# A change to a kernel

A Trainium2 kernel in raw Bass for eight cores. Each change is traced through the code before it is run; then its result is given, and at the end why.

## The inputs

From the reference program:

~~~python
D_MODEL = 1024
BATCH = 8
SEQ = 2048
DEPTH = 2
MIX_WIDTH = D_MODEL // 2
RET_HEADS = 4
RET_V_DIM = MIX_WIDTH // RET_HEADS
RET_QK_DIM = RET_V_DIM // 2
RET_CHUNK = 128
SC_WIDTH = MIX_WIDTH
SC_KERNEL = 3
CF_WIDTH = MIX_WIDTH
CF_KERNEL = 31
N_BRANCH = 3
D_FF = int(round(8 * D_MODEL / 3 / 256)) * 256
FFN_KERNEL = 3
ROPE_BASE = 10000.0
EPS = 1e-6
IN_SIZES = [RET_HEADS * RET_QK_DIM, RET_HEADS * RET_QK_DIM, MIX_WIDTH, MIX_WIDTH,
            SC_WIDTH, SC_WIDTH, SC_WIDTH, CF_WIDTH, CF_WIDTH, N_BRANCH * D_MODEL]
IN_WIDTH = sum(IN_SIZES)
def setup_inputs(seed: int = 0) -> dict:
    key = jax.random.key(seed)
    ks = jax.random.split(key, 20)
    f32 = jnp.float32
    def w(k, shape, fan_in):
        return jax.random.normal(k, shape, f32) * (fan_in ** -0.5)
    def gain(k, shape):
        return 1.0 + 0.02 * jax.random.normal(k, shape, f32)
    def small(k, shape):
        return 0.01 * jax.random.normal(k, shape, f32)
    L = DEPTH
    return {
        "x": jax.random.normal(ks[0], (BATCH, SEQ, D_MODEL), f32),
        "norm_mix_pre": gain(ks[1], (L, D_MODEL)),
        "norm_mix_post": gain(ks[2], (L, D_MODEL)),
        "norm_ffn_pre": gain(ks[3], (L, D_MODEL)),
        "norm_ffn_post": gain(ks[4], (L, D_MODEL)),
        "w_in": w(ks[5], (L, D_MODEL, IN_WIDTH), D_MODEL),
        "w_ret_out": w(ks[6], (L, MIX_WIDTH, D_MODEL), MIX_WIDTH),
        "sc_conv_w": w(ks[7], (L, SC_KERNEL, SC_WIDTH), SC_KERNEL),
        "w_sc_out": w(ks[8], (L, SC_WIDTH, D_MODEL), SC_WIDTH),
        "cf_conv_w": w(ks[9], (L, CF_KERNEL, CF_WIDTH), CF_KERNEL),
        "cf_conv_b": small(ks[10], (L, CF_WIDTH)),
        "cf_ln_g": gain(ks[11], (L, CF_WIDTH)),
        "cf_ln_b": small(ks[12], (L, CF_WIDTH)),
        "w_cf_out": w(ks[13], (L, CF_WIDTH, D_MODEL), CF_WIDTH),
        "w_o": w(ks[14], (L, D_MODEL, D_MODEL), D_MODEL),
        "w_up": w(ks[15], (L, D_MODEL, 2 * D_FF), D_MODEL),
        "ffn_conv_w": w(ks[16], (L, FFN_KERNEL, 2 * D_FF), FFN_KERNEL),
        "w_down": w(ks[17], (L, D_FF, D_MODEL), D_FF),
    }
~~~

## The kernel

This version passes the check below. Parts that the changes do not touch are left out, as marked.

~~~python
import numpy as np
import concourse.bass as bass
import concourse.mybir as mybir
from concourse.bass_utils import run_bass_kernel_spmd
F32 = mybir.dt.float32
BF16 = mybir.dt.bfloat16
AF = mybir.ActivationFunctionType
ALU = mybir.AluOpType
D = 1024
SEQ = 2048
NL = 2
NFF = 22
EPS = 1e-6
RING_B = 32 * 1024
LAG = {"m": 3, "f": 2}
WD_AT = (1, 2, 4, 6, 7, 9, 11, 12, 14, 16, 17)
PV_MIXPRE, PV_FFNPRE, PV_SCW, PV_CFW, PV_CFB, PV_LNG, PV_LNB, PV_FGW, PV_FVW = 0, 8, 16, 28, 156, 160, 164, 168, 234
NPV = 300
C_ID, C_DM, C_XI, C_ZS, C_GC, C_DL = 0, 128, 640, 896, 1152, 1154
NCST = 1186
def _blk(w):
    K, n = w.shape
    return np.ascontiguousarray(w.reshape(K // 128, 128, n).transpose(1, 0, 2)).reshape(128, -1)
# ... lines 24 to 77 left out
    def fm(vec, nchunk):
        return np.asarray(vec, np.float32).reshape(nchunk, 128).T
# ... lines 80 to 93 left out
def make_consts():
    cst = np.zeros((128, NCST), np.float64)
    cst[:, C_ID:C_ID + 128] = np.eye(128)
    cst[:, C_DL:C_DL + 32] = np.tile(0.5 * np.eye(32), (4, 1))
# ... lines 98 to 117 left out
class Sem:
    def __init__(self, nc, name):
        self.name = name
        self.h = nc.alloc_semaphore(name=name)
        self.n = 0
        self.at = {}
    def inc(self, key, by=1):
        self.n += by
        self.at[key] = self.n
        return by
    def note(self, key):
        self.at[key] = self.n
    def count(self, key):
        return self.at.get(key, 0)
class Sketch:
    def wait_ge(self, *a):
        return self
    def then_inc(self, *a):
        return self
    def op(self, *a, **k):
        return self
# ... lines 139 to 141 left out
    def __init__(self, e):
        self.e = e
        self.past = {}
    def wait_ge(self, sem, key):
        v = sem.count(key)
        if self.past.get(sem.name, 0) < v:
            self.past[sem.name] = v
            self.e.wait_ge(sem.h, v)
class Banks:
    def __init__(self, first):
        self.first = first
        self.at = {}
        self.reset()
    def reset(self):
        self.g = 0
        self.size = 8
        self.freed = [self.first] * 8
    def take(self, key, sem, freed_key, n=1, at=None):
        if at is None:
            if n == 2:
                self.g += self.g % 2
            at = self.g % self.size
            self.g += n
        free = self.freed[at:at + n]
        self.freed[at:at + n] = [(sem, freed_key)] * n
        self.at[key] = at
        return at, (free[0] if n == 1 else free)
def build():
    nc = bass.Bass("TRN2", target_bir_lowering=False, dynamic_dma_scratch_size=16384)
    blocks, offs, WCOLS = weight_blocks()
    x_d = nc.dram_tensor("x", [SEQ, D], F32, kind="ExternalInput").ap()
    wst_d = nc.dram_tensor("wst", [NL, 128, WCOLS], F32, kind="ExternalInput").ap()
    pv_d = nc.dram_tensor("pv", [128, NL, NPV], F32, kind="ExternalInput").ap()
    gbc_d = nc.dram_tensor("gbc", [NL, 4, 128, D], F32, kind="ExternalInput").ap()
    cst_d = nc.dram_tensor("cst", [128, NCST], F32, kind="ExternalInput").ap()
    rope_d = nc.dram_tensor("rope", [2, 128, SEQ], F32, kind="ExternalInput").ap()
    out_d = nc.dram_tensor("out", [SEQ, D], F32, kind="ExternalOutput").ap()
    X = nc.alloc_sbuf_tensor("X", [128, 8, D], F32)
    HT = nc.alloc_sbuf_tensor("HT", [128, 8, 1024], BF16)
    RING = nc.alloc_sbuf_tensor("RING", [128, RING_B // 2], BF16)
    CST = nc.alloc_sbuf_tensor("CST", [128, NCST], F32)
    PV = nc.alloc_sbuf_tensor("PVt", [128, NL, NPV], F32)
    GPOST = nc.alloc_sbuf_tensor("GPOST", [128, D], F32)
    GPRE = nc.alloc_sbuf_tensor("GPRE", [128, D], F32)
    IDB = nc.alloc_sbuf_tensor("IDB", [128, 128], BF16)
    ONEC = nc.alloc_sbuf_tensor("ONEC", [128, 128], BF16)
    RS = nc.alloc_sbuf_tensor("RS", [128, NL, 2, 128], F32)
    RB = nc.alloc_sbuf_tensor("RB", [128, NL, 2, 256], BF16)
    PH = nc.alloc_sbuf_tensor("PH", [128, NL, 4, 2], BF16)
    GH = nc.alloc_sbuf_tensor("GH", [128, NL, 4, 30], BF16)
    FH = nc.alloc_sbuf_tensor("FH", [128, NL, 2, NFF, 2], F32)
    HC = nc.alloc_sbuf_tensor("HC", [128, 2, NFF, 2], F32)
    HCT = nc.alloc_sbuf_tensor("HCT", [128, 2, NFF], F32)
    SM = nc.alloc_sbuf_tensor("SMALL", [128, 64], F32)
    NRM = nc.alloc_sbuf_tensor("NRM", [128, 4, 8], F32)
    HALF = nc.alloc_sbuf_tensor("HALF", [128, 4], F32)
    PS = nc.alloc_psum_tensor("PS", [128, 8, 512], F32)
    ARENA = nc.alloc_sbuf_tensor("arena", [128, 105 * 512], BF16)
    def place(kb, shape, dtype):
        n = int(np.prod(shape))
        o = int(kb * 512)
        a = ARENA[:, o:o + n * (2 if dtype == F32 else 1)]
        if dtype == F32:
            a = a.bitcast(F32)
        if len(shape) == 1:
            return a
        if len(shape) == 2:
            return a.rearrange("p (a b) -> p a b", a=shape[0])
        return a.rearrange("p (a b c) -> p a b c", a=shape[0], b=shape[1])
    ART, AST, ACFT = place(0, [4, 1024], BF16), place(8, [4, 1024], BF16), place(16, [4, 1024], BF16)
    QT, KT, QXT = place(24, [2, 1024], BF16), place(28, [2, 1024], BF16), place(32, [2, 1024], BF16)
    ROPE = [place(66, [2, 512], F32), place(36, [2, 512], F32)]
    T1, T2 = [place(40 + 2 * i, [512], F32) for i in range(2)], [place(44 + 2 * i, [512], F32) for i in range(2)]
    CX, SB = [place(48 + 2 * i, [512], F32) for i in range(2)], [place(48 + 2 * i, [512], F32) for i in range(2)]
    VB, SG = [place(52 + i, [512], BF16) for i in range(2)], [place(54 + i, [512], BF16) for i in range(2)]
    KZ, SMK = [place(56 + i, [256], BF16) for i in range(2)], [place(58 + i, [512], BF16) for i in range(2)]
    ON, AA = [place(60 + 2 * i, [512], F32) for i in range(2)], [place(64 + i, [512], BF16) for i in range(2)]
    PJ, BJ = [place(66 + 3 * i, [1026], BF16) for i in range(2)], [place(72 + 2 * i, [1024], BF16) for i in range(2)]
    DGS = [place(76 + i, [3, 128], BF16) for i in range(2)]
    G, CB = place(78, [4, 1056], BF16), [place(24 + 2 * j, [1024], BF16) for j in range(4)]
    CSQ = [place(kb, [1024], BF16) for kb in (36, 38, 32, 34)]
    SH = [place(kb, [4, 1052], BF16) for kb in (88, 96.25, 66, 8)]
    WT = place(40, [4, 32, 32], BF16)
    MU, RSTD, LNT = place(88, [1024], F32), place(92, [1024], F32), [place(96 + 4 * i, [1024], F32) for i in range(2)]
    MT = place(24, [8, 1024], BF16)
    SGM = [place(40 + 2 * i, [512], F32) for i in range(3)]
    MM_, TM = [place(46 + 2 * i, [512], F32) for i in range(2)], [place(50 + 2 * i, [512], F32) for i in range(2)]
    WD, ACTT = place(0, [NFF, 1024], BF16), place(44, [NFF, 1024], BF16)
    ACC = [[place(88 + 8 * i + 4 * gv, [1024], F32) for gv in range(2)] for i in range(2)]
    PN = {"f": [place(76 + 4 * i, [1024], F32) for i in range(2)], "m": [place(88 + 4 * i, [1024], F32) for i in range(2)]}
    HN = {"f": [place(84 + 2 * i, [1024], BF16) for i in range(2)], "m": [place(96 + 2 * i, [1024], BF16) for i in range(2)]}
    SQ = {"f": [place(72 + 2 * i, [1024], BF16) for i in range(2)], "m": [place(100 + 2 * i, [1024], BF16) for i in range(2)]}
# ... lines 234 to 236 left out
    NS = 4
# ... lines 238 to 241 left out
    for i, (s, name) in enumerate(stream):
        size = 2 * offs[name][1] * offs[name][2]
        if top + size > RING_B:
            top = 0
        lies.append((top, top + size))
        over.append(max([j for j in range(i) if lies[j][0] < top + size and lies[j][1] > top], default=-1))
        top += size
    def ring(s, name):
        lo, hi = lies[block_no[(s, name)]]
        return RING[:, lo // 2:hi // 2].rearrange("p (k n) -> p k n", n=offs[name][2])
    def before(s, i):
        return (s, i - 1) if i > 0 else (s - 2, 7)
    with nc.cleanup_on_exit():
# ... lines 255 to 260 left out
        sh_in = [Sem(nc, "sh_in%d" % i) for i in range(4)]
        pre_mm, qk_mm, ret_mm, sc_mm = Sem(nc, "pre_mm"), Sem(nc, "qk_mm"), Sem(nc, "ret_mm"), Sem(nc, "sc_mm")
        cf_mm, ln_mm, mrg_mm, y_mm, up_mm = Sem(nc, "cf_mm"), Sem(nc, "ln_mm"), Sem(nc, "mrg_mm"), Sem(nc, "y_mm"), Sem(nc, "up_mm")
        pre_act, ret_act, sc_act, cf_act = Sem(nc, "pre_act"), Sem(nc, "ret_act"), Sem(nc, "sc_act"), Sem(nc, "cf_act")
        ln_pool, ln_act, mrg_act, post_act, up_act = Sem(nc, "ln_pool"), Sem(nc, "ln_act"), Sem(nc, "mrg_act"), Sem(nc, "post_act"), Sem(nc, "up_act")
        cst_dve = Sem(nc, "cst_dve")
        pre_dve, qk_dve, ret_dve, sc_dve = Sem(nc, "pre_dve"), Sem(nc, "qk_dve"), Sem(nc, "ret_dve"), Sem(nc, "sc_dve")
# ... lines 268 to 270 left out
        sems = [cst_in, pv_in, wd_in, gpost_in, gpre_in, *x_in, *rope_in, *ring_in, *out_sent, *sh_in,
                pre_mm, qk_mm, ret_mm, sc_mm, cf_mm, ln_mm, mrg_mm, y_mm, up_mm,
                pre_act, ret_act, sc_act, cf_act, ln_act, mrg_act, post_act, up_act,
                cst_dve, pre_dve, qk_dve, ret_dve, sc_dve, cf_dve, ln_dve, mrg_dve, post_dve, up_dve,
                pre_pool, post_pool, ret_pool, up_pool, ln_pool]
        banks = Banks((cst_in, "none"))
        def bank(key):
            return PS[:, banks.at[key], :]
        def pair(key):
            b = banks.at[key]
            return PS[:, b:b + 2, :].rearrange("p a b -> p (a b)")
        def bank_b(key):
            return PS[:, banks.at[key], :].bitcast(BF16)[:, 0:512]
        def bank_w(key):
            return PS[:, banks.at[key], :].bitcast(BF16)
        HS = [0, 2, 1, 3]
        def tensor_prog(pe):
            def block_ready(s, name):
                i = block_no[(s, name)]
                pe.wait_ge(ring_in[i % 8], i)
            def ht_ready(s, sub, t):
                pe.wait_ge(pre_act, (s, sub, t, "ht"))
            def transposes(s, sub, t, spare=None):
                k = (s, sub, t)
                if spare is None:
                    b, free = banks.take(("tr",) + k, pre_act, k + ("ht",))
                    pe.wait_ge(*free)
                else:
                    banks.at[("tr",) + k] = spare
                pe.wait_ge(pre_dve, k + ("hn",))
                for kc in range(8):
                    tr = pe.e.transpose(out=bank_w(("tr",) + k)[:, kc * 128:(kc + 1) * 128], in_=HN[sub][t % 2][:, kc * 128:(kc + 1) * 128],
                                        identity=IDB[:])
                tr.then_inc(pre_mm.h, pre_mm.inc(k))
            def late_transposes(s, sub, lag):
                for t in range(8 - lag, 8):
                    transposes(s, sub, t)
            def qk(s):
                for pt in range(2):
                    for which in ("q", "k"):
                        W = ring(s, which)
                        block_ready(s, which)
                        ht_ready(s, "m", pt * 4 + 3)
                        for c in range(2):
                            for half in range(2):
                                key = (s, which, pt, c, half)
                                b, free = banks.take(("qk",) + key, qk_dve, key)
                                pe.wait_ge(*free)
                                for kc in range(8):
# ... lines 320 to 326 left out
            def ret_front(s, i):
# ... lines 328 to 333 left out
                ht_ready(s, "m", i)
                b, free = banks.take(("v",) + k, ret_act, k + ("v",))
                pe.wait_ge(*free)
                for kc in range(8):
                    t = pe.e.matmul(PS[:, b, :], lhsT=HT[:, kc, tok], rhs=Wv[:, kc, :], start=kc == 0, stop=kc == 7)
                t.then_inc(ret_mm.h, ret_mm.inc(k + ("v",)))
                block_ready(s, "g")
                b, free = banks.take(("g",) + k, ret_act, k + ("g",))
                pe.wait_ge(*free)
                for kc in range(8):
                    t = pe.e.matmul(PS[:, b, :], lhsT=HT[:, kc, tok], rhs=Wg[:, kc, :], start=kc == 0, stop=kc == 7)
                t.then_inc(ret_mm.h, ret_mm.inc(k + ("g",)))
                b, free = banks.take(("kt",) + k, ret_dve, k + ("kz",))
                pe.wait_ge(*free)
                pe.wait_ge(qk_dve, (s, "rope", "k", i // 4, 1))
# ... lines 349 to 351 left out
                for ab in range(2):
                    b, free = banks.take(("s%d" % ab,) + k, ret_dve, k + ("sm%d" % ab,))
                    pe.wait_ge(*free)
                for h in range(4):
# ... lines 356 to 360 left out
            def ret_out(s, i):
# ... lines 362 to 365 left out
                for ab in range(2):
                    b, free = banks.take(("o%d" % ab,) + k, ret_act, k + ("on",), at=6 + ab)
                    pe.wait_ge(*free)
                pe.wait_ge(ret_act, k + ("v",))
# ... lines 370 to 382 left out
                if n < 15:
                    b, free = banks.take(("kv",) + k, ret_dve, k + ("rs",))
                    pe.wait_ge(*free)
                    pe.wait_ge(ret_dve, k + ("kz",))
# ... lines 387 to 390 left out
            def ret_tail(s, i):
                k = (s, i)
                b, free = banks.take(("at",) + k, ret_act, k + ("art",))
                pe.wait_ge(*free)
                pe.wait_ge(ret_dve, k + ("aa",))
                for k4 in range(4):
                    t = pe.e.transpose(out=bank_b(("at",) + k)[:, k4 * 128:(k4 + 1) * 128],
                                       in_=AA[i % 2][:, k4 * 128:(k4 + 1) * 128], identity=IDB[:])
                t.then_inc(ret_mm.h, ret_mm.inc(k + ("at",)))
# ... lines 400 to 418 left out
            def sc_front(s, j):
                W = ring(s, "sc%d" % j)
                block_ready(s, "sc%d" % j)
                for pt in range(2):
                    for c in range(3):
                        key = (s, j, pt, c)
                        b, free = banks.take(("sc",) + key, sc_dve if c == 2 else sc_act, key)
                        pe.wait_ge(*free)
                        for kc in range(8):
# ... lines 428 to 431 left out
            def sc_tail(s, j):
                for pt in range(2):
                    key = (s, j, pt, "u")
                    b, free = banks.take(("sc",) + key, sc_dve, key)
                    pe.wait_ge(*free)
                    pe.wait_ge(sc_dve, (s, j, 1, 2))
                    for t3 in range(3):
                        t = pe.e.matmul(PS[:, b, :], lhsT=DGS[j % 2][:, t3, :], rhs=PJ[j % 2][:, pt * 512 + t3:pt * 512 + t3 + 512],
                                        start=t3 == 0, stop=t3 == 2)
                    t.then_inc(sc_mm.h, sc_mm.inc(key))
            def sc(s):
                sc_front(s, 0)
                for j in range(4):
                    if j < 3:
                        sc_front(s, j + 1)
                    sc_tail(s, j)
                sc_mm.note(("end", s))
            def cf_front(s, j, pt):
                W = ring(s, "cf%d" % j)
                block_ready(s, "cf%d" % j)
                for c in range(2):
                    key = (s, j, pt, c)
                    b, free = banks.take(("cf",) + key, cf_dve, (s, j, pt))
                    if c == 1:
                        banks.freed[b] = (cf_act, key)
                    pe.wait_ge(*free)
                    for kc in range(8):
                        t = pe.e.matmul(PS[:, b, :], lhsT=W[:, kc, c * 128:(c + 1) * 128],
                                        rhs=HT[:, kc, pt * 512:(pt + 1) * 512], start=kc == 0, stop=kc == 7)
                    t.then_inc(cf_mm.h, cf_mm.inc(key))
                if pt == 1:
                    cf_mm.note(("block", block_no[(s, "cf%d" % j)]))
            def cf_conv(s, j):
                for pt in range(2):
                    key = (s, j, pt, "u")
                    b, free = banks.take(("cf",) + key, cf_act, (s, j, pt, "csq"))
                    pe.wait_ge(*free)
                    pe.wait_ge(sh_in[j], s)
                    pe.wait_ge(cf_dve, (s, "wt"))
                    for p in range(8):
                        for c in range(4):
                            t = pe.e.matmul(PS[c * 32:(c + 1) * 32, b, :], lhsT=WT[:, j, c * 8 + p, :],
                                            rhs=SH[j][:, c, pt * 512 + 4 * p:pt * 512 + 4 * p + 512], start=p == 0, stop=p == 7)
                    t.then_inc(cf_mm.h, cf_mm.inc(key))
            def ln(s):
                for what, src in (("m", CB), ("e2", CSQ)):
                    key = (s, what)
                    b, free = banks.take(("ln",) + key, ln_act if what == "m" else ln_dve, (s, "msq") if what == "m" else (s, "var"), 2)
                    for f in free:
                        pe.wait_ge(*f)
                    for pt in range(2):
                        pe.wait_ge(cf_act, (s, 3, pt, "csq"))
                        for j in range(4):
                            t = pe.e.matmul(PS[:, b + pt, :], lhsT=ONEC[:], rhs=src[j][:, pt * 512:(pt + 1) * 512], start=j == 0, stop=j == 3)
                    t.then_inc(ln_mm.h, ln_mm.inc(key))
            def merge(s):
                AB = [ART, AST, ACFT]
                for f in range(8):
                    W = ring(s, "gb%d" % f)
                    Wg = W[:, 0, 0:3072].rearrange("p (k n) -> p k n", n=384)
                    Wb = W[:, 0, 3072:4608].rearrange("p (k n) -> p k n", n=384)
                    block_ready(s, "gb%d" % f)
                    for pt in range(2):
                        sl = slice(pt * 512, (pt + 1) * 512)
                        for br in range(3):
                            key = (s, f, pt, br)
                            b, free = banks.take(("mg",) + key, mrg_act, key)
                            pe.wait_ge(*free)
                            for kc in range(8):
                                t = pe.e.matmul(PS[:, b, :], lhsT=Wg[:, kc, br * 128:(br + 1) * 128], rhs=HT[:, kc, sl],
                                                start=kc == 0, stop=kc == 7)
                            t.then_inc(mrg_mm.h, mrg_mm.inc(key + ("g",)))
                            b, free = banks.take(("my",) + key, mrg_dve, key)
                            pe.wait_ge(*free)
                            if br == 0:
                                pe.wait_ge(ret_act, (s, 7, "art"))
                            elif br == 1:
                                pe.wait_ge(sc_dve, (s, 3, 1, "u"))
                            else:
                                pe.wait_ge(ln_act, (s, "c", 3))
                            for k4 in range(4):
                                t = pe.e.matmul(PS[:, b, :], lhsT=Wb[:, k4, br * 128:(br + 1) * 128], rhs=AB[br][:, k4, sl],
                                                start=k4 == 0, stop=k4 == 3)
                            t.then_inc(mrg_mm.h, mrg_mm.inc(key + ("y",)))
                    mrg_mm.note(("block", block_no[(s, "gb%d" % f)]))
            def wo(s):
                for t in range(8):
                    k = (s, "f", t)
                    pe.wait_ge(mrg_dve, (s, 7, t // 4, 2, "mt"))
                    b, free = banks.take(("y",) + k, post_dve, k + ("t",), 2)
                    for f in free:
                        pe.wait_ge(*f)
                    for h in range(2):
                        Wo = ring(s, "wo%d" % h)
                        block_ready(s, "wo%d" % h)
                        for kc in range(8):
                            y = pe.e.matmul(PS[:, b + h, :], lhsT=MT[:, kc, t * 128:(t + 1) * 128], rhs=Wo[:, kc, :],
                                            start=kc == 0, stop=kc == 7)
                    y.then_inc(y_mm.h, y_mm.inc(k))
                    if t >= LAG["m"]:
                        transposes(s, "f", t - LAG["m"])
                for h in range(2):
                    y_mm.note(("block", block_no[(s, "wo%d" % h)]))
            def up(s):
                def take(j):
                    at = []
                    for gv in range(2):
                        b, free = banks.take(("up", s, j, gv), up_dve, (s, j, gv), 2)
                        for f in free:
                            pe.wait_ge(*f)
                        at.append(b)
                    return at
                def half(at, j, gv, pt):
                    W = ring(s, "up%d" % j)
                    for kc in range(8):
                        u = pe.e.matmul(PS[:, at[gv] + pt, :], lhsT=W[:, kc, gv * 128:(gv + 1) * 128],
                                        rhs=HT[:, kc, pt * 512:(pt + 1) * 512], start=kc == 0, stop=kc == 7)
                    if pt == 1:
                        u.then_inc(up_mm.h, up_mm.inc((s, j, gv)))
                        if gv == 1:
                            up_mm.note(("block", block_no[(s, "up%d" % j)]))
                at = [take(0), take(1)]
                spare = [at[1][0] + 1, at[1][1] + 1, at[1][0] + 1]
                late = list(range(8 - LAG["m"], 8))
                ht_ready(s, "f", 3)
                block_ready(s, "up0")
                half(at[0], 0, 0, 0)
                half(at[0], 0, 1, 0)
                transposes(s, "f", late[0], spare[0])
                block_ready(s, "up1")
                half(at[1], 1, 0, 0)
                transposes(s, "f", late[1], spare[1])
                half(at[1], 1, 1, 0)
                ht_ready(s, "f", late[0])
                transposes(s, "f", late[2], spare[2])
                ht_ready(s, "f", 7)
                for j in range(2):
                    for gv in range(2):
                        half(at[j], j, gv, 1)
                for j in range(2, NFF):
                    block_ready(s, "up%d" % j)
                    at = take(j)
                    for gv in range(2):
                        for pt in range(2):
                            half(at, j, gv, pt)
            def down(s):
                for t in range(8):
                    k = (s + 1, "m", t)
                    b, free = banks.take(("y",) + k, post_dve, k + ("t",), 2)
                    for f in free:
                        pe.wait_ge(*f)
                    if t == 0:
                        order = [(h, kc) for h in range(2) for kc in range(NFF - 1)] + [(0, NFF - 1), (1, NFF - 1)]
                    else:
                        order = [(h, kc) for h in range(2) for kc in range(NFF)]
                    pe.wait_ge(wd_in, (s, 10))
                    for h, kc in order:
                        pe.wait_ge(up_pool, (s, max(kc, NFF - 2)))
                        y = pe.e.matmul(PS[:, b + h, :], lhsT=ACTT[:, kc, t * 128:(t + 1) * 128], rhs=WD[:, kc, h * 512:(h + 1) * 512],
                                        start=kc == 0, stop=kc == NFF - 1)
                    y.then_inc(y_mm.h, y_mm.inc(k))
                    if s + 1 < NS and t >= LAG["f"]:
                        transposes(s + 1, "m", t - LAG["f"])
                y_mm.note(("down", s))
            pe.wait_ge(cst_dve, "idb")
            for t in range(8 - LAG["f"]):
                transposes(0, "m", t)
            for s in range(NS):
                qk(s)
                ret(s)
                ln(s)
                sc(s)
                merge(s)
                wo(s)
                up(s)
                down(s)
        def scalar_prog(act):
            def square_y(k):
                t = k[2]
                act.wait_ge(y_mm, k)
                act.wait_ge(post_act, (k[0], k[1], t - 2))
                act.e.activation(out=SQ[k[1]][t % 2], in_=pair(("y",) + k), func=AF.Square, scale=1.0 / 32.0,
                                 accum_out=NRM[:, 0, t:t + 1]).then_inc(post_act.h, post_act.inc(k))
            def square_x(k):
                s, sub, t = k
                if s in (0, 2) and sub == "m":
                    act.wait_ge(x_in[t], s)
                else:
                    act.wait_ge(post_dve, k + ("x",))
                act.wait_ge(pre_mm, (s, sub, t - 2))
                act.e.activation(out=HN[sub][t % 2], in_=X[:, t, :], func=AF.Square, scale=1.0 / 32.0,
                                 accum_out=NRM[:, 2, t:t + 1]).then_inc(pre_act.h, pre_act.inc(k + ("ss",)))
            def evict(k):
                s, sub, t = k
                act.wait_ge(pre_mm, k)
                act.e.activation(out=HT[:, :, t * 128:(t + 1) * 128], in_=bank_w(("tr",) + k).rearrange("p (a b) -> p a b", b=128),
                                 func=AF.Copy).then_inc(pre_act.h, pre_act.inc(k + ("ht",)))
            def boundary(s, sub, lag):
                for t in range(8):
                    square_y((s, sub, t))
                    if s < NS:
                        if t >= 1:
                            square_x((s, sub, t - 1))
                        if t >= lag:
                            evict((s, sub, t - lag))
                if s < NS:
                    square_x((s, sub, 7))
                    for t in range(8 - lag, 8):
                        evict((s, sub, t))
            def ret_front(s, i):
                k = (s, i)
                act.wait_ge(ret_mm, k + ("v",))
                act.wait_ge(ret_mm, (s, i - 2, "kv"))
                act.e.activation(out=VB[i % 2], in_=bank(("v",) + k), func=AF.Copy).then_inc(ret_act.h, ret_act.inc(k + ("v",)))
                act.wait_ge(ret_mm, k + ("g",))
                act.wait_ge(ret_dve, (s, i - 2, "aa"))
                act.e.activation(out=SG[i % 2], in_=bank(("g",) + k), func=AF.Silu).then_inc(ret_act.h, ret_act.inc(k + ("g",)))
            def ret_norm(s, i):
                k = (s, i)
                act.wait_ge(ret_dve, k + ("nmr",))
                for h in range(4):
                    a = act.e.activation(out=ON[i % 2][:, h * 128:(h + 1) * 128],
                                         in_=bank(("o%d" % (h // 2),) + k)[:, (h % 2) * 128:(h % 2) * 128 + 128],
                                         func=AF.Identity, scale=SM[:, 4 + h:5 + h], bias=SM[:, 12 + h:13 + h])
                a.then_inc(ret_act.h, ret_act.inc(k + ("on",)))
            def ret_tail(s, i):
                k = (s, i)
                act.wait_ge(ret_mm, k + ("at",))
                act.e.activation(out=ART[:, :, i * 128:(i + 1) * 128], in_=bank_b(("at",) + k).rearrange("p (k n) -> p k n", n=128),
                                 func=AF.Copy).then_inc(ret_act.h, ret_act.inc(k + ("art",)))
            def sc_front(s, j):
                for pt in range(2):
                    key = (s, j, pt)
                    act.wait_ge(sc_mm, key + (0,))
                    act.wait_ge(sc_dve, (s, j - 2, pt, "u"))
                    act.e.activation(out=BJ[j % 2][:, pt * 512:(pt + 1) * 512], in_=bank(("sc",) + key + (0,)), func=AF.Copy
                                     ).then_inc(sc_act.h, sc_act.inc(key + (0,)))
                    act.wait_ge(sc_mm, key + (1,))
                    act.wait_ge(sc_dve, (s, j - 1, pt, 2))
                    act.e.activation(out=CX[pt], in_=bank(("sc",) + key + (1,)), func=AF.Copy
                                     ).then_inc(sc_act.h, sc_act.inc(key + (1,)))
            def cf_front(s, j, pt):
                key = (s, j, pt, 1)
                act.wait_ge(cf_mm, key)
                if j > 0:
                    act.wait_ge(cf_dve, (s, j - 1, pt))
                act.e.activation(out=SB[pt], in_=bank(("cf",) + key), func=AF.Tanh, scale=0.5).then_inc(cf_act.h, cf_act.inc(key))
            def cf_conv(s, j):
                l = s % 2
                bias = PV[:, l, PV_CFB + j:PV_CFB + j + 1]
                for pt in range(2):
                    key = (s, j, pt)
                    sl = slice(pt * 512, (pt + 1) * 512)
                    act.wait_ge(cf_mm, key + ("u",))
                    act.e.activation(out=CB[j][:, sl], in_=bank(("cf",) + key + ("u",)), func=AF.Identity, bias=bias
                                     ).then_inc(cf_act.h, cf_act.inc(key + ("cb",)))
                    act.e.activation(out=CSQ[j][:, sl], in_=bank(("cf",) + key + ("u",)), func=AF.Square, bias=bias
                                     ).then_inc(cf_act.h, cf_act.inc(key + ("csq",)))
            def ln_mean(s):
                act.wait_ge(ln_mm, (s, "m"))
                act.e.activation(out=MU, in_=pair(("ln", s, "m")), func=AF.Copy).then_inc(ln_act.h, ln_act.inc((s, "mu")))
                act.e.activation(out=RSTD, in_=pair(("ln", s, "m")), func=AF.Square).then_inc(ln_act.h, ln_act.inc((s, "msq")))
            def ln_root(s):
                act.wait_ge(ln_dve, (s, "var"))
                act.e.activation(out=RSTD, in_=RSTD, func=AF.Ln).then_inc(ln_act.h, ln_act.inc((s, "log")))
                act.wait_ge(ln_act, (s, "log"))
                act.e.activation(out=RSTD, in_=RSTD, func=AF.Exp, scale=-0.5).then_inc(ln_act.h, ln_act.inc((s, "rstd")))
            def ln_silu(s, j):
                l = s % 2
                act.wait_ge(ln_pool, (s, j))
                act.e.activation(out=ACFT[:, j, :], in_=LNT[j % 2], func=AF.Silu, scale=PV[:, l, PV_LNG + j:PV_LNG + j + 1],
                                 bias=PV[:, l, PV_LNB + j:PV_LNB + j + 1]).then_inc(ln_act.h, ln_act.inc((s, "c", j)))
            def merge(s):
                for f in range(8):
                    for pt in range(2):
                        for br in range(3):
                            key = (s, f, pt, br)
                            act.wait_ge(mrg_mm, key + ("g",))
                            act.wait_ge(mrg_dve, (s,) + ((f, 0, br) if pt else (f - 1, 1, br)))
                            act.e.activation(out=SGM[br], in_=bank(("mg",) + key), func=AF.Tanh, scale=0.5).then_inc(mrg_act.h, mrg_act.inc(key))
            def up(s):
                l, hf = s % 2, s // 2
                for j in range(NFF):
                    for gv, col in ((0, PV_FGW), (1, PV_FVW)):
                        key = (s, j, gv)
                        act.wait_ge(up_mm, key)
                        act.wait_ge(up_pool, (s, j - 2))
                        c = col + j * 3 + 2
                        a = act.e.activation(out=ACC[j % 2][gv], in_=pair(("up",) + key), func=AF.Copy, scale=PV[:, l, c:c + 1])
                        if hf == 0:
                            a = act.e.activation(out=FH[:, l, gv, j, :], in_=pair(("up",) + key)[:, 1022:1024], func=AF.Copy)
                        a.then_inc(up_act.h, up_act.inc(key))
                    act.wait_ge(up_dve, (s, j, 0))
                    act.e.activation(out=ACC[j % 2][0], in_=ACC[j % 2][0], func=AF.Silu).then_inc(up_act.h, up_act.inc((s, j, "s")))
            for t in range(8):
                square_x((0, "m", t))
                if t >= 1:
                    evict((0, "m", t - 1))
            evict((0, "m", 7))
            act.wait_ge(pv_in, "pv")
            for s in range(NS):
                cf_front(s, 0, 0)
                for i in range(8):
                    ret_front(s, i)
                    if i >= 1:
                        ret_norm(s, i - 1)
                    if i < 7:
                        cf_front(s, (i + 1) // 2, (i + 1) % 2)
                    else:
                        cf_conv(s, 0)
                    if i >= 1:
                        ret_tail(s, i - 1)
                cf_conv(s, 1)
                ret_norm(s, 7)
                cf_conv(s, 2)
                ret_tail(s, 7)
                cf_conv(s, 3)
                ln_mean(s)
                sc_front(s, 0)
                ln_root(s)
                for j in range(4):
                    if j < 3:
                        sc_front(s, j + 1)
                    ln_silu(s, j)
                merge(s)
                boundary(s, "f", LAG["m"])
                up(s)
                boundary(s + 1, "m", LAG["f"])
        def vector_prog(dve):
            def post_gain(k):
                s, sub, t = k
                dve.wait_ge(gpost_in, (s, sub))
                dve.wait_ge(y_mm, k)
                dve.wait_ge(post_act, k)
                dve.e.tensor_tensor(out=PN[sub][t % 2], in0=pair(("y",) + k), in1=GPOST[:], op=ALU.mult
                                    ).then_inc(post_dve.h, post_dve.inc(k + ("t",)))
            def post_add(k):
                s, sub, t = k
                dve.wait_ge(post_pool, k)
                dve.wait_ge(post_dve, k + ("t",))
                dve.e.scalar_tensor_tensor(out=X[:, t, :], in0=PN[sub][t % 2], scalar=NRM[:, 1, t:t + 1], in1=X[:, t, :],
                                           op0=ALU.mult, op1=ALU.add).then_inc(post_dve.h, post_dve.inc(k + ("x",)))
            def pre(k):
                s, sub, t = k
                dve.wait_ge(pre_pool, k)
                dve.wait_ge(gpre_in, (s, sub))
                dve.e.scalar_tensor_tensor(out=HN[sub][t % 2], in0=X[:, t, :], scalar=NRM[:, 3, t:t + 1], in1=GPRE[:],
                                           op0=ALU.mult, op1=ALU.mult).then_inc(pre_dve.h, pre_dve.inc(k + ("hn",)))
            def boundary(s, sub):
                for t in range(8):
                    post_gain((s, sub, t))
                    post_add((s, sub, t))
                    if s < NS and t >= 1:
                        pre((s, sub, t - 1))
                if s < NS:
                    pre((s, sub, 7))
            def qk(s):
                for pt in range(2):
                    dve.wait_ge(rope_in[pt], s)
                    rp = ROPE[pt]
                    for which in ("q", "k"):
                        dst = QT if which == "q" else KT
                        for c in range(2):
                            key = (s, which, pt, c)
                            dve.wait_ge(qk_mm, key + (0,))
                            dve.e.tensor_tensor(out=T1[c], in0=bank(("qk",) + key + (0,)), in1=rp[:, 0, :], op=ALU.mult
                                                ).then_inc(qk_dve.h, qk_dve.inc(key + (0,)))
                            dve.wait_ge(qk_mm, key + (1,))
                            dve.e.tensor_tensor(out=T2[c], in0=bank(("qk",) + key + (1,)), in1=rp[:, 1, :], op=ALU.mult
                                                ).then_inc(qk_dve.h, qk_dve.inc(key + (1,)))
                            dve.wait_ge(qk_dve, key + (1,))
                            dve.e.tensor_tensor(out=dst[:, c, pt * 512:(pt + 1) * 512], in0=T1[c], in1=T2[c], op=ALU.add
                                                ).then_inc(qk_dve.h, qk_dve.inc((s, "rope", which, pt, c)))
                            if which == "q":
                                dve.wait_ge(qk_dve, (s, "rope", which, pt, c))
                                for r4 in range(4):
                                    cs = slice(pt * 512 + r4 * 128, pt * 512 + (r4 + 1) * 128)
                                    t = dve.e.tensor_tensor(out=QXT[:, c, cs], in0=QT[:, c, cs],
                                                            in1=CST[:, C_XI + c * 128:C_XI + (c + 1) * 128], op=ALU.mult)
                                t.then_inc(qk_dve.h, qk_dve.inc((s, "qx", pt)))
            def ret_front(s, i):
                l, hf = s % 2, s // 2
                n = hf * 8 + i
                k = (s, i)
                dve.wait_ge(ret_mm, k + ("kt",))
                dve.wait_ge(ret_mm, (s, i - 2, "kv"))
                dve.e.tensor_tensor(out=KZ[i % 2], in0=bank_b(("kt",) + k)[:, 0:256], in1=zsfull, op=ALU.mult
                                    ).then_inc(ret_dve.h, ret_dve.inc(k + ("kz",)))
                dve.wait_ge(ret_mm, k + ("s",))
                dve.wait_ge(ret_mm, (s, i - 2, "o"))
                for ab in range(2):
                    dve.e.tensor_tensor(out=SMK[i % 2][:, ab * 256:(ab + 1) * 256], in0=bank(("s%d" % ab,) + k)[:, 0:256],
                                        in1=dmask[:, ab * 256:(ab + 1) * 256], op=ALU.mult
                                        ).then_inc(ret_dve.h, ret_dve.inc(k + ("sm%d" % ab,)))
            def ret_state(s, i):
                l, hf = s % 2, s // 2
                n = hf * 8 + i
                k = (s, i)
                if n < 15:
                    dve.wait_ge(ret_mm, k + ("kv",))
                    if i == 0:
                        dve.wait_ge(ret_dve, ("state", s))
                    else:
                        dve.wait_ge(ret_dve, (s, i - 1, "rb"))
                    for p in range(2):
                        for jj in range(2):
                            rows = slice(jj * 64, (jj + 1) * 64)
                            t = dve.e.scalar_tensor_tensor(
                                out=RS[rows, l, p, :], in0=RS[rows, l, p, :], scalar=CST[rows, C_GC + p:C_GC + p + 1],
                                in1=bank(("kv",) + k)[rows, p * 256 + jj * 128:p * 256 + (jj + 1) * 128], op0=ALU.mult, op1=ALU.add)
                    t.then_inc(ret_dve.h, ret_dve.inc(k + ("rs",)))
                    dve.wait_ge(ret_dve, k + ("rs",))
                    dve.wait_ge(ret_mm, k + ("o",))
                    for jj in range(2):
                        rows = slice(jj * 64, (jj + 1) * 64)
                        t = dve.e.tensor_copy(out=RB[rows, l, :, jj * 128:(jj + 1) * 128], in_=RS[rows, l])
                    t.then_inc(ret_dve.h, ret_dve.inc(k + ("rb",)))
                dve.wait_ge(ret_mm, k + ("o",))
                dve.wait_ge(ret_act, (s, i - 1, "on"))
                for h in range(4):
                    t = dve.e.bn_stats(out=SM[:, 40 + h * 6:46 + h * 6],
                                       in_=bank(("o%d" % (h // 2),) + k)[:, (h % 2) * 128:(h % 2) * 128 + 128])
                t.then_inc(ret_dve.h, ret_dve.inc(k + ("bst",)))
                dve.wait_ge(ret_dve, k + ("bst",))
                for h in range(4):
                    t = dve.e.bn_aggr(out=SM[:, 20 + h * 2:22 + h * 2], in_=SM[:, 40 + h * 6:46 + h * 6])
                t.then_inc(ret_dve.h, ret_dve.inc(k + ("mv",)))
            def ret_norm(s, i):
                k = (s, i)
                mv3 = SM[:, 20:28].rearrange("p (h t) -> p h t", t=2)
                dve.wait_ge(ret_dve, k + ("mv",))
                dve.wait_ge(ret_pool, k + ("rstd",))
                dve.e.scalar_tensor_tensor(out=SM[:, 12:16], in0=mv3[:, :, 0], scalar=-1.0, in1=SM[:, 4:8], op0=ALU.mult, op1=ALU.mult
                                           ).then_inc(ret_dve.h, ret_dve.inc(k + ("nmr",)))
                dve.wait_ge(ret_act, k + ("on",))
                dve.wait_ge(ret_act, k + ("g",))
                dve.wait_ge(ret_mm, (s, i - 2, "at"))
                dve.e.tensor_tensor(out=AA[i % 2], in0=ON[i % 2], in1=SG[i % 2], op=ALU.mult).then_inc(ret_dve.h, ret_dve.inc(k + ("aa",)))
            def sc_front(s, j):
                l, hf = s % 2, s // 2
                P = PJ[j % 2]
                dve.wait_ge(sc_mm, (s, j - 2, 1, "u"))
                if hf == 0:
                    dve.e.memset(P[:, 0:2], 0.0).then_inc(sc_dve.h, sc_dve.inc((s, j, "h")))
                else:
                    dve.wait_ge(sc_dve, (s - 2, j, "ph"))
                    dve.e.tensor_copy(out=P[:, 0:2], in_=PH[:, l, j, :]).then_inc(sc_dve.h, sc_dve.inc((s, j, "h")))
# ... lines 879 to 889 left out
            def sc_tail(s, j):
                for pt in range(2):
                    key = (s, j, pt)
                    dve.wait_ge(sc_mm, key + ("u",))
                    dve.wait_ge(sc_act, key + (0,))
                    dve.e.tensor_tensor(out=AST[:, j, pt * 512:(pt + 1) * 512], in0=bank(("sc",) + key + ("u",)),
                                        in1=BJ[j % 2][:, pt * 512:(pt + 1) * 512], op=ALU.mult
                                        ).then_inc(sc_dve.h, sc_dve.inc(key + ("u",)))
            def cf_taps(s):
                l = s % 2
                dve.wait_ge(cf_mm, (s - 1, 3, 1, "u"))
                dve.wait_ge(qk_dve, (s, "rope", "k", 1, 1))
                for j in range(4):
                    w = PV[:, l, PV_CFW + j * 32:PV_CFW + (j + 1) * 32]
                    t = dve.e.tensor_tensor(out=WT[:, j], in0=CST[:, C_DL:C_DL + 32].unsqueeze(1).to_broadcast([128, 32, 32]),
                                            in1=w.unsqueeze(2).to_broadcast([128, 32, 32]), op=ALU.mult)
                t.then_inc(cf_dve.h, cf_dve.inc((s, "wt")))
# ... lines 907 to 922 left out
            def ln_var(s):
                dve.wait_ge(ln_mm, (s, "e2"))
                dve.wait_ge(ln_act, (s, "msq"))
                dve.e.scalar_tensor_tensor(out=RSTD, in0=pair(("ln", s, "e2")), scalar=EPS, in1=RSTD, op0=ALU.add, op1=ALU.subtract
                                           ).then_inc(ln_dve.h, ln_dve.inc((s, "var")))
            def ln_center(s, j):
                dve.wait_ge(ln_act, (s, "mu"))
                if j >= 2:
                    dve.wait_ge(ln_act, (s, "c", j - 2))
                dve.e.tensor_tensor(out=LNT[j % 2], in0=CB[j], in1=MU, op=ALU.subtract).then_inc(ln_dve.h, ln_dve.inc((s, "d", j)))
# ... lines 933 to 1019 left out
        def pool_prog(pool):
# ... lines 1021 to 1036 left out
            def load(i):
                s, name = stream[i]
                o, kc, n = offs[name]
                lo, hi = lies[i]
                if over[i] >= 0:
                    pool.wait_ge(*used(over[i]))
                if i >= 8:
                    pool.wait_ge(*used(i - 8))
                pool.e.dma_start(out=RING[:, lo // 2:hi // 2].rearrange("p (a b) -> p a b", b=512),
                                 in_=wst_d[s % 2, :, o:o + kc * n].rearrange("p (a b) -> p a b", b=512)
                                 ).then_inc(ring_in[i % 8].h, ring_in[i % 8].inc(i, 16))
            def load_after(done):
                while loaded[0] < len(stream) and max(over[loaded[0]], loaded[0] - 8) <= done:
                    load(loaded[0])
                    loaded[0] += 1
            def root(dst, src, n, sem, key, eps=EPS):
                pool.e.tensor_scalar(out=dst, in0=src, scalar1=eps, scalar2=None, op0=ALU.add).then_inc(sem.h, sem.inc(key + ("eps",)))
                pool.wait_ge(sem, key + ("eps",))
                pool.e.tensor_tensor(out=dst, in0=dst, in1=HALF[:, 0:n], op=ALU.pow).then_inc(sem.h, sem.inc(key))
            def root_y(k):
                t = k[2]
                pool.wait_ge(post_act, k)
                root(NRM[:, 1, t:t + 1], NRM[:, 0, t:t + 1], 1, post_pool, k, 4 * EPS if k[1] == "f" else EPS)
            def root_x(k):
                t = k[2]
                pool.wait_ge(pre_act, k + ("ss",))
                root(NRM[:, 3, t:t + 1], NRM[:, 2, t:t + 1], 1, pre_pool, k)
            def boundary(s, sub):
                for t in range(8):
                    root_y((s, sub, t))
                    if s < NS and t >= 1:
                        root_x((s, sub, t - 1))
                if s < NS:
                    root_x((s, sub, 7))
# ... lines 1071 to 1114 left out
            def x_load(s, t):
                n = s // 2 * 8 + t
                sp.e.dma_start(out=X[:, t, :], in_=x_d[n * 128:(n + 1) * 128, :]).then_inc(x_in[t].h, x_in[t].inc(s, 16))
            def gains(s, sub):
                if sub == "f":
                    sp.e.dma_start(out=GPOST[:], in_=gbc_d[s % 2, 1]).then_inc(gpost_in.h, gpost_in.inc((s, sub), 16))
                    sp.e.dma_start(out=GPRE[:], in_=gbc_d[s % 2, 2]).then_inc(gpre_in.h, gpre_in.inc((s, sub), 16))
                    return
                if s > 0:
                    sp.e.dma_start(out=GPOST[:], in_=gbc_d[(s - 1) % 2, 3]).then_inc(gpost_in.h, gpost_in.inc((s, sub), 16))
                if s < NS:
                    sp.e.dma_start(out=GPRE[:], in_=gbc_d[s % 2, 0]).then_inc(gpre_in.h, gpre_in.inc((s, sub), 16))
            def rope(s, pt):
                c = s // 2 * 1024 + pt * 512
                sp.e.dma_start(out=ROPE[pt], in_=rope_d[:, :, c:c + 512].rearrange("t p n -> p t n")
                               ).then_inc(rope_in[pt].h, rope_in[pt].inc(s, 16))
# ... lines 1131 to 1172 left out
            def _(e):
                tensor_prog(Eng(e))
            @block.scalar
            def _(e):
                scalar_prog(Eng(e))
            @block.vector
            def _(e):
                vector_prog(Eng(e))
            @block.gpsimd
            def _(e):
                pool_prog(Eng(e))
            @block.sync
            def _(e):
                sync_prog(Eng(e))
    return nc
def kernel(**inputs):
    x = np.asarray(inputs["x"], np.float32)
    B = x.shape[0]
# ... lines 1191 to 1202 left out
~~~

## The check

Each version is built for the chip and then run in the instruction-level simulator with its race detector on. The run must end, and the outputs must be finite and agree with the reference within bounds. A version can fail by a data race, a semaphore race, a deadlock, NaN or inf, wrong values, a read of memory that it has not written, or a refusal by the build. The simulator fills memory that was never written with NaN and refuses most reads of bytes that still belong to an earlier tile. The race detector takes semaphore waits and drains, with what follows from them, as order. Queue order serves between TensorE's matmuls and transposes, except in the row-tile case below; on another engine it does not order a compute instruction's write after an earlier compute instruction's read, whatever the distance. It also counts as data races, when nothing orders them, two engines on one PSUM bank and 32-partition quadrant, reads included; two matmuls from different row tiles of one tiling mode into one bank and quadrant; and two Pool instructions in which different Q7 cores both read or both write the same 16 partitions, the cores being counted from each operand's start partition. A wait on an engine's compute instruction covers its earlier compute instructions. Most reads of SBUF or PSUM bytes last written under another tensor's name are refused, padding included.

## Change 1, to the kernel above

~~~diff
--- before.py
+++ after.py
@@ -550,13 +550,14 @@
                         u.then_inc(up_mm.h, up_mm.inc((s, j, gv)))
                         if gv == 1:
                             up_mm.note(("block", block_no[(s, "up%d" % j)]))
-                at = [take(0), take(1)]
-                spare = [at[1][0] + 1, at[1][1] + 1, at[1][0] + 1]
+                at = [take(0)]
                 late = list(range(8 - LAG["m"], 8))
                 ht_ready(s, "f", 3)
                 block_ready(s, "up0")
                 half(at[0], 0, 0, 0)
                 half(at[0], 0, 1, 0)
+                at.append(take(1))
+                spare = [at[1][0] + 1, at[1][1] + 1, at[1][0] + 1]
                 transposes(s, "f", late[0], spare[0])
                 block_ready(s, "up1")
                 half(at[1], 1, 0, 0)
@@ -609,7 +610,7 @@
             def square_y(k):
                 t = k[2]
                 act.wait_ge(y_mm, k)
-                act.wait_ge(post_act, (k[0], k[1], t - 2))
+                act.wait_ge(pre_act, (k[0], k[1], t - 2, "ss"))
                 act.e.activation(out=SQ[k[1]][t % 2], in_=pair(("y",) + k), func=AF.Square, scale=1.0 / 32.0,
                                  accum_out=NRM[:, 0, t:t + 1]).then_inc(post_act.h, post_act.inc(k))
             def square_x(k):
@@ -618,8 +619,9 @@
                     act.wait_ge(x_in[t], s)
                 else:
                     act.wait_ge(post_dve, k + ("x",))
-                act.wait_ge(pre_mm, (s, sub, t - 2))
-                act.e.activation(out=HN[sub][t % 2], in_=X[:, t, :], func=AF.Square, scale=1.0 / 32.0,
+                act.wait_ge(post_act, k)
+                act.wait_ge(pre_act, (s, sub, t - 2, "ss"))
+                act.e.activation(out=SQ[sub][t % 2], in_=X[:, t, :], func=AF.Square, scale=1.0 / 32.0,
                                  accum_out=NRM[:, 2, t:t + 1]).then_inc(pre_act.h, pre_act.inc(k + ("ss",)))
             def evict(k):
                 s, sub, t = k
~~~

### Trace

1. The diff, in order.
 - `up`, first hunk: `take(1)` and the computation of `spare` move below the two `half(at[0], 0, gv, 0)` calls. Touches four PSUM banks and their freeing waits on PE.
 - `square_y`: the wait `post_act (.., t - 2)` becomes `pre_act (.., t - 2, "ss")`. Touches `SQ[sub][t % 2]`.
 - `square_x`: the wait `pre_mm (s, sub, t - 2)` goes. `post_act k` and `pre_act (.., t - 2, "ss")` come in. The scratch output moves from `HN[sub][t % 2]` to `SQ[sub][t % 2]`.

2. Does the moved `take(1)` change bank numbers? The calls to `banks.take` keep their order: the last `wo` calls, then `take(0)`, `take(1)`, `take(2)`. Transposes with `spare` set never call `take`, and `half` never does. So `g` and `freed` go through the same sequence. `half(at[0], ...)` writes only the banks of `take(0)`, whose waits still come first. `spare` is first used after the waits of `take(1)`. PE merely meets those waits later, so no cycle arises. Closed.

3. `SQ` in `square_x`: bf16 `[1024]`, the same shape and dtype as `HN`, on ACT in SBUF; legal. Nothing printed reads it; only `accum_out` is used. Boundary order on ACT is `square_y(t)`, `square_x(t-1)`, `evict(t-lag)`. For slot 0: `square_y(0)`, `square_x(0)` waits `post_act` of 0, `square_y(2)` waits "ss" of 0, `square_x(2)` waits `post_act` of 2. Each wait names an instruction already queued on ACT, so there is no deadlock. In the opening loop (s=0, "m") no `post_act` key exists, the count is 0, and "ss" of t-2 orders the writes.

4. The final boundary, s = NS = 4: no `square_x` runs, so `pre_act (4, "m", t-2, "ss")` has no key and `count` returns 0. What orders `square_y(2)` after `square_y(0)` on `SQ["m"][0]`? Only `y_mm` remains as a wait. `down` takes two banks per t and makes no transposes at the end, so y of t reuses the pair of t-4, whose `post_gain` waited `post_act` of t-4. That covers t-4, not t-2. A write after a write on ACT is left to queue order alone; this is a suspect overlap, though nothing depends on the data.

5. The removed wait `pre_mm (s, sub, t - 2)` also stood before something else. `pre(k)` on DVE writes `HN[sub][t % 2]` after `pre_pool k` and `gpre_in`. `pre_pool k` follows `root_x`, which waits `pre_act k + ("ss",)`. Through that chain `square_x(t)` carried the fact that PE had finished `transposes(t-2)`, which reads the same `HN` slot. Does another wait still carry it?

6. Opening loop: `square_x(t)` stands after `evict(t-2)` on ACT, and `evict` waits `pre_mm` of t-2. Covered. "m" boundaries use lag 2: `square_x(2)` is issued in trip 3, after `evict(0)` of trip 2, which waited `pre_mm` of 0. At t=7, `square_x(7)` follows `evict(5)`. Covered too.

7. "f" boundaries use `LAG["m"]` = 3. `square_x(2)` is issued in trip 3, between `square_y(3)` and `evict(0)`. The evictions before it: none. So `pre_mm` of (s, "f", 0) has not been waited for on ACT. For t=5, evictions reach 2 and 3 is needed; for t=7, they reach 4 and 5 is needed.

8. Other routes for `pre(2)`: DVE has run `post_gain(3)` and `post_add(3)`, which need `y_mm` of 3, `post_act` of 3 and `post_pool` of 3. Pool's `root_y(3)` needs the same. In `wo`, trip 3 issues the matmuls of y(3) with its increment, and only then `transposes(s, "f", 0)`. So `y_mm` of 3 covers no transposes. `gpre_in` has one value per boundary and does not depend on transpose 0. No printed wait orders the read of `HN["f"][0]` by `transposes(0)` before the DVE write by `pre(2)`.

9. The late ones: `transposes(s, "f", 5)` runs in `up`, after two halves and the waits of `take(1)`, while `pre(7)` needs y(7) and its chain, which reaches the transposes of 4 but not those of 5. The same exposure, with wider room. The Trainium skill's architecture overview says engines run in parallel and synchronise only through semaphores.

10. Weighing: the first hunk is sound. The HN write after an unordered PE read is present at every "f" boundary, first at s=0, t=2, whatever the timing. Step 4's overlap comes later. If the DVE write really overtook PE, values would be wrong as well, but the unordered pair itself is met first. Omitted lines of `sync_prog` and `pool_prog` do not alter the printed chain. The forecast is a data race on `HN["f"]`.

Verdict before the run: it fails with a data race (chance of passing: 4 in 100).

### Result

The version failed with a data race.

~~~text
RaceCondition: Single-core race (core 0)
WRITE(arena) without proper synchronization with prior op READ(arena) which is PE instruction #1719, but this WRITE is only synchronized with PE instructions through #1718.
Prior Instruction I-2096 :  PE Matmult out=[dt.bfloat16@PS_set+4096:[[8192, 128], [1, 128]]] in=[dt.bfloat16@IDB_set:[[128, 128], [1, 128]], dt.bfloat16@arena_set+43008:[[53760, 128], [1, 128]]] start_tensor_calc=True stop_tensor_calc=True is_transpose=True tile_size=(128, 128) tile_position=(0, 0) 
Current Instruction I-16340 : DVE TensorScalarPtr out=[dt.bfloat16@arena_set+43008:[[53760, 128], [1, 1024]]] in=[dt.float32@X_set+2048:[[8192, 128], [1, 1024]], dt.float32@NRM_set+26:[[32, 128], [1, 1]], dt.float32@GPRE_set:[[1024, 128], [1, 1024]]] op0=AluOpType.mult reverse0=False op1=AluOpType.mult reverse1=False apply_transpose=False is_tensor_scalar_addr=False is_scalar_tensor_tensor=True is_tensor_tensor_scan=False negate_second_output=False  update:S[pre_dve]++1
~~~

## Trying a fix

Step 8 found it: READ #1719 is the kc=0 matmul of `transposes(0, "f", 0)`; #1718 ends y(3). The WRITE is `pre` of t=2: arena+43008 is `HN["f"][0]`, X+2048 t=2, NRM+26 column 2. DVE needs `pre_mm`. Step 4's final `SQ` gap is mended too.

~~~diff
--- before.py
+++ after.py
@@ -611,4 +611,5 @@
                 t = k[2]
                 act.wait_ge(y_mm, k)
+                act.wait_ge(post_act, (k[0], k[1], t - 2))
                 act.wait_ge(pre_act, (k[0], k[1], t - 2, "ss"))
                 act.e.activation(out=SQ[k[1]][t % 2], in_=pair(("y",) + k), func=AF.Square, scale=1.0 / 32.0,
@@ -778,4 +779,5 @@
                 dve.wait_ge(pre_pool, k)
                 dve.wait_ge(gpre_in, (s, sub))
+                dve.wait_ge(pre_mm, (s, sub, t - 2))
                 dve.e.scalar_tensor_tensor(out=HN[sub][t % 2], in0=X[:, t, :], scalar=NRM[:, 3, t:t + 1], in1=GPRE[:],
                                            op0=ALU.mult, op1=ALU.mult).then_inc(pre_dve.h, pre_dve.inc(k + ("hn",)))
~~~

`pre(t)` now follows the transposes of t-2, the last readers of its slot, in both kinds of boundary. No cycle arises: those transposes need only earlier `pre` results and bank frees that do not depend on `pre(t)`; for t=7 the `take(1)` waits are met by `evict(4)` or earlier. The restored `post_act` wait names an ACT instruction already issued. The remaining risk is a left-out line that relied on the old scratch writes into `HN`. Chance of passing: 91 in 100.

The patched version passed the check.

The run confirms that the first fault is gone and no other shows; the patched version was not run on a chip. It cures the fault and keeps the change, except that it restores the `post_act` wait. Neither wait was tested alone. Where `square_x` runs, the restored `post_act` wait only repeats order that "ss" gives.

The forecast's "met by `evict(4)` or earlier" is inexact: with eight banks in rotation, `take(1)` also reuses the pair of y(7), so it waits for `post_gain(7)`, which DVE issues before `pre(7)`. The forecast's "need only" also leaves out that on PE `transposes(s, "f", 5)` stands behind `ht_ready(s, "f", 3)` and `block_ready(s, "up0")`; the loads of the ring lie partly in left-out lines, and the run met both waits.

## Why change 1 failed

The rule that decides the case comes from code and message: the next compute instruction that writes a slot must be ordered after the slot's reader on another engine, by a wait of its own or through a chain of waits. Before the change, the `pre_mm` wait in `square_x` gave that order, and it reached `pre` through "ss", `root_x` and `pre_pool`. The Trainium skill's architecture overview calls unsynchronised concurrent access to one memory a real hazard, so a chip could transpose the new tile in place of the old; no run shows how often.

The trace in hindsight. The first forecast, a data race on `HN["f"]`, was right. Steps 7 and 8 decided it.

One statement in step 8 is false: "Pool's `root_y(3)` needs the same". Apart from its own `eps` step, `root_y` waits only `post_act` of 3, and `y_mm` through it; it produces `post_pool` of 3 and does not need it. The conclusion stands.

Step 10's "Omitted lines of `sync_prog` and `pool_prog` do not alter the printed chain" rested on left-out lines; the message now supports it.

Whether step 4's overlap on `SQ` in the last boundary fails alone was not run; the patched version restores `post_act (.., t - 2)` and so does not have it. Step 9's late pair was not reached by the message; the `pre_mm` wait in `pre` covers it.

To carry over. When a scratch write moves out of a reused buffer and takes its wait along, list which later writers of that buffer, on other engines, got their order from that wait. Test the remaining chain at every lag the code uses, here 2 and 3.
